# A change to a kernel

A Trainium2 kernel in raw Bass. Each change is traced through the code before it is run; then its result is given, and at the end why.

## The inputs

From the reference program:

~~~python
D_MODEL = 1024
BATCH = 1
SEQ = 512
DEPTH = 2
DEC_BATCH = 8
DEC_SEQ = 4
PAST_LEN = 1024
PAGE_SIZE = 128
N_MIXERS = 2
N_NSA = (DEPTH + 1) // 2
N_ML = DEPTH // 2
NSA_HEADS = 16
NSA_KV_HEADS = 4
NSA_HPG = NSA_HEADS // NSA_KV_HEADS
HEAD_DIM = D_MODEL // NSA_HEADS
CMP_LEN = 32
CMP_STRIDE = 16
CMP_HID = HEAD_DIM
SEL_BLK = 64
SEL_TOPK = 16
WINDOW = 512
Q_BLK = 128
FORCE_BONUS = 1e4
NSA_Q_W = NSA_HEADS * HEAD_DIM
NSA_KV_W = NSA_KV_HEADS * HEAD_DIM
NSA_IN = NSA_Q_W + 6 * NSA_KV_W + 3 * NSA_HEADS
ML_HEADS = 8
ML_DQK = D_MODEL // (2 * ML_HEADS)
ML_DV = D_MODEL // ML_HEADS
ML_CHUNK = 64
ML_QK_W = ML_HEADS * ML_DQK
ML_V_W = ML_HEADS * ML_DV
ML_IN = 2 * ML_QK_W + 2 * ML_V_W + 2 * ML_HEADS
D_FF = 4 * D_MODEL
CONV_W = 3
RMS_EPS = 1e-6
MASK_NEG = -1e30
kernel_name = "nsa_mlstm_hybrid_decode_step"
~~~

The reference program's inputs, by name, type and shape:

~~~text
x_prompt: float32 [1, 512, 1024]
x_sample: float32 [8, 4, 1024]
cache_nsa_kv: float32 [1, 80, 128, 4, 4, 64]
cache_nsa_win: float32 [1, 8, 512, 2, 4, 64]
state_mlstm_C: float32 [1, 8, 8, 128, 64]
state_mlstm_n: float32 [1, 8, 8, 64]
state_mlstm_m: float32 [1, 8, 8]
state_ffn_conv: float32 [2, 8, 2, 8192]
page_table: int32 [8, 8]
norm_g: float32 [2, 4, 1024]
w_nsa_in: float32 [1, 1024, 2608]
w_nsa_out: float32 [1, 1024, 1024]
w_cmp1: float32 [1, 2, 32, 64, 64]
w_cmp2: float32 [1, 2, 64, 64]
cmp_pos: float32 [1, 32, 2, 64]
w_ml_in: float32 [1, 1024, 3088]
b_ml_gate: float32 [1, 2, 8]
ml_head_norm: float32 [1, 1024]
w_ml_out: float32 [1, 1024, 1024]
w_ffn_up: float32 [2, 1024, 8192]
ffn_conv_w: float32 [2, 3, 8192]
ffn_conv_b: float32 [2, 8192]
w_ffn_down: float32 [2, 4096, 1024]
~~~

## The kernel

This version passes the check below. Parts that the changes do not touch are left out, as marked.

~~~python
from contextlib import ExitStack
import concourse.bass as bass
import numpy as np
from concourse import mybir
F32 = mybir.dt.float32
I32 = mybir.dt.int32
ALU = mybir.AluOpType
ACT = mybir.ActivationFunctionType
AX = mybir.AxisListType.X
P = 128
D = 1024
KT = D // P
SEQ = 512
NB, NS = 8, 4
SMP = NB * NS
T = SEQ + SMP
HALF = T // 2
# ... lines 18 to 21 left out
FLOOR = -1e26
PAST = 1024
PAGES, PAGE = 8, 128
HEADS, GROUPS, HPG, HD = 16, 4, 4, 64
# ... lines 26 to 29 left out
MLH, DQK, DV = 8, 64, 128
TILES = [(i * P, P) for i in range(SEQ // P)] + [(SEQ, SMP)]
# ... lines 32 to 79 left out
class Chain:
    def __init__(self, eng, sem, base=0):
        self.eng, self.sem, self.base, self.k = eng, sem, base, 0
    def link(self, ins):
        self.k += 1
        ins.then_inc(self.sem, 1)
        self.eng.wait_ge(self.sem, self.base + self.k)
# ... lines 87 to 90 left out
M_AO = M_AO0 + 8
M_DN = [M_AO + 8, 0]
M_MG = M_DN[0] + 16
M_ML = M_MG + 10
M_MV = M_ML + 8
M_MOG = M_MV + 10
M_MO0 = M_MOG + 8
# ... lines 98 to 108 stand in the diff
    return 2 + SUM_ORDER.index((idx, h))
W_Q, W_KV, W_AO = 0, 4, 10
W_ML = W_AO + 4 + 32
# ... lines 112 to 138 left out
def trunk(nc, A, O, at, n_const):
    ctx = ExitStack()
    with ctx:
        def sb(name, width, dt=F32, rows=P):
            return ctx.enter_context(nc.sbuf_tensor(name, [rows, width], dt))
        def sem(name):
            return ctx.enter_context(nc.semaphore(name))
        PS = ctx.enter_context(nc.psum_tensor("PS", [P, 8, 512], F32))
        XT = sb("XT", KT * T)[:, :].rearrange("p (k t) -> p k t", k=KT)
# ... lines 148 to 150 left out
        CONST = sb("CONST", n_const)
        ring = sb("ring", RING * SLOT)
        R = ring[:, :].rearrange("p (s k c) -> p s k c", s=RING, k=KT)
        NG = sb("NG", 64)
# ... lines 155 to 160 left out
        eps = sb("eps", 1)
        turn = sb("turn", 4)
        RT = sb("RT", T)
        RR = sb("RR", T)
        PT_I = sb("PT_I", PAGES * NB, I32, 1)
        ARENA = 30900
        arena = sb("arena", ARENA)
# ... lines 168 to 171 left out
        ident = CONST[:, at["ident"][0]:at["ident"][0] + P]
# ... lines 173 to 182 left out
        ZT = arena[:, ARENA - KT * T:ARENA].rearrange("p (k t) -> p k t", k=KT)
        SQ = arena[:, 0:KT * T].rearrange("p (k t) -> p k t", k=KT)
        a = area(0)
        KVP = a(4 * KVW, "p (i c) -> p i c", i=4)
        KVS = a(KVW)
# ... lines 188 to 194 left out
        BP = a(8)
        CJ = a(16 * 256, "p (l c) -> p l c", l=8)
        ct_at = a.place[0]
        CT = a(3 * 512, "p (s g c j) -> p s g c j", s=3, g=4, c=2)
# ... lines 199 to 205 left out
        BC = a(496, "p (s g i j) -> p s g i j", s=2, g=2, i=4)
        SB = a(4 * 512, "p (s c) -> p s c", s=4)
        PTS = a(4 * 512, "p (s c) -> p s c", s=4)
        ST = a(4 * 6, "p (s f g) -> p s f g", s=4, f=3)
# ... lines 210 to 221 left out
        ULS = f(64 * 16, "p (c r) -> p c r", c=64)
        ULP = f(64 * 2, "p (c r) -> p c r", c=64)
# ... lines 224 to 234 left out
        YS2 = [quad(arena[:, u0_ + i * 4 * HALF:u0_ + (i + 1) * 4 * HALF]) for i in range(4)]
        YS3 = [quad(HTF[:, i * 4 * HALF:(i + 1) * 4 * HALF]) for i in range(4)]
        YS4 = [[(0, quad(arena[:, u0_ + 16 * HALF:u0_ + 20 * HALF]))],
               [(0, quad(ring[:, SLOT:SLOT + 4 * HALF]))],
               [(0, quad(ring[:, SLOT + 4 * HALF:SLOT + 7 * HALF])),
                (3, quad(arena[:, free0 + 1536:free0 + 1536 + HALF]))],
               [(0, quad(arena[:, free0 + 1536 + HALF:free0 + 1536 + 3 * HALF])),
                (2, quad(CONST[:, P + 1536:P + 1536 + 2 * HALF]))]]
        def y_sum4(kg, k):
            for k0, ap in YS4[kg][::-1]:
# ... lines 245 to 252 stand in the diff
        s_ = area(0)
        WBK = [s_(1024, "p (i c) -> p i c", i=4) for _ in range(2)]
# ... lines 255 to 258 left out
        def rows_at(n, b):
            return CJ if b == 0 else (CJR if n == 0 else QT[:, :, 0:SEQ])
        KTW = [KTS[:, b, :, 0:SEQ] for b in range(2)]
        s_ = area(scratch_at)
        KTB = [s_(2048, "p (g t) -> p g t", g=2) for _ in range(2)]
        SP_ = s_(1664)
        QB = s_(4 * ROWS, "p (b g r) -> p b g r", b=2, g=2)
        KC2 = [KCT, s_(128, "p (g j) -> p g j", g=2)]
        VC2 = [VC, s_(256)]
        SST, SE = s_(12), s_(60)
# ... lines 269 to 271 left out
        QM = m_(4 * T, "p (n t) -> p n t", n=4)
        KM = m_(4 * T, "p (n t) -> p n t", n=4)
# ... lines 274 to 282 left out
        TK = m_(120, "p (i q h) -> p i q h", i=5, q=3)
# ... lines 284 to 286 left out
        MP, DC, GB, DCT = m_(12, rows=MLH), m_(12, rows=MLH), m_(2, rows=MLH), m_(8, rows=MLH)
# ... lines 288 to 290 left out
        def in_ring(n, rows=P):
# ... lines 292 to 298 left out
        N0 = in_ring(512, NB).rearrange("p (h d) -> p h d", h=MLH)
        EXS = in_ring(256, SMP).rearrange("p (h t) -> p h t", h=MLH)
# ... lines 301 to 306 stand in the diff
        s_sq, s_ss, s_rt, s_nrm = sem("s_sq"), sem("s_ss"), sem("s_rt"), sem("s_nrm")
        s_sqz, s_sqx = sem("s_sqz"), sem("s_sqx")
        s_dc, s_gth = sem("s_dc"), sem("s_gth")
        s_mm = sem("s_mm")
        s_qe, s_kve, s_ge, s_tk, s_tke = sem("s_qe"), sem("s_kve"), sem("s_ge"), sem("s_tk"), sem("s_tke")
        s_kvo, s_gso, s_gsi = sem("s_kvo"), sem("s_gso"), sem("s_gsi")
        s_z = sem("s_z")
        s_sil, s_sip, s_sie = sem("s_sil"), sem("s_sip"), sem("s_sie")
        s_pad, s_cvd, s_gel, s_y, s_ul = (sem(n) for n in ("s_pad", "s_cvd", "s_gel", "s_y", "s_ul"))
        s_pr, s_ev, s_ac, s_su, s_xs, s_c1, s_cva = (
            sem(n) for n in ("s_pr", "s_ev", "s_ac", "s_su", "s_xs", "s_c1", "s_cva"))
        s_ys, s_dp, s_da, s_de = (sem(n) for n in ("s_ys", "s_dp", "s_da", "s_de"))
# ... lines 319 to 322 left out
        s_rowe, s_tkm, s_tkv, s_ktm, s_kwv, s_rd = (
            sem(n) for n in ("s_rowe", "s_tkm", "s_tkv", "s_ktm", "s_kwv", "s_rd"))
        s_c0, s_c0t, s_c0e, s_n0t, s_qx = (sem(n) for n in ("s_c0", "s_c0t", "s_c0e", "s_n0t", "s_qx"))
        s_ma, s_md1, s_mex, s_md2, s_min, s_mi1, s_mit, s_md3, s_md4 = (
            sem(n) for n in ("s_ma", "s_md1", "s_mex", "s_md2", "s_min", "s_mi1", "s_mit", "s_md3", "s_md4"))
        s_ms, s_mrt, s_hv, s_mt, s_mo = (sem(n) for n in ("s_ms", "s_mrt", "s_hv", "s_mt", "s_mo"))
        s_kb, s_cu, s_cn, s_nu, s_nn, s_cst2 = (sem(n) for n in ("s_kb", "s_cu", "s_cn", "s_nu", "s_nn", "s_cst2"))
        s_cp, s_cpe, s_mlo, s_cso = (sem(n) for n in ("s_cp", "s_cpe", "s_mlo", "s_cso"))
        s_kvp, s_cjz, s_cjp = sem("s_kvp"), sem("s_cjz"), sem("s_cjp")
        s_cjl, s_slk, s_slv, s_wbk, s_wbv = ([sem(f"{n}{b}") for b in range(2)]
                                             for n in ("s_cjl", "s_slk", "s_slv", "s_wbk", "s_wbv"))
        s_bp, s_bpe, s_ctp, s_cte, s_cm, s_t1, s_t2, s_gl, s_kc, s_kce = (
# ... lines 335 to 347 stand in the diff
        def fill_names(n):
            first = [("a", n, 0, a_) for a_ in range(8)]
# ... lines 350 to 361 left out
        def turn_engines(name):
            kind = name[0]
# ... lines 364 to 375 left out
        def turned(a_, bank):
            for g2 in range(2):
                for l2 in range(2):
                    dst = CT[64 * l2:64 * l2 + 64, a_ % 3].rearrange("p g c j -> p g (c j)")[:, g2:4:2, :]
                    src = PS[64 * g2:64 * g2 + 64, bank, l2:512:2]
                    yield g2, dst, src.rearrange("p (g x) -> p g x", g=2)
        def turned_pair(t, bank):
            for g2 in range(2):
                for l2 in range(2):
                    dst = CT[64 * l2:64 * l2 + 64, t % 3].rearrange("p g c j -> p g (c j)")[:, g2:4:2, :]
# ... lines 386 to 450 left out
        def nsa_pe(pe):
            mm, tr = nc.tensor.matmul, nc.tensor.transpose
# ... lines 453 to 741 left out
        def nsa_act(act):
# ... lines 743 to 815 left out
            def second_batch(n, heads_of):
# ... lines 817 to 827 left out
                for c in range(2):
                    last = nc.scalar.activation(GL[:, c, :, 0:NCMP], T2[:, c, :, 0:NCMP], ACT.Gelu_apprx_tanh,
                                                bias=BP[:, c:c + 1])
# ... lines 831 to 860 left out
        def nsa_dve(dve, chain):
# ... lines 862 to 873 left out
            def joined(e8, e1):
                dve.wait_ge(s_cm, e8 + 8)
                for c in range(2):
                    last = v.tensor_copy(T1[0:HD, c, :, 0:NCMP],
                                         PS[HD:P, 2 + c, 0:256].rearrange("p (g j) -> p g j", g=4)[:, :, 1:64])
                last.then_inc(s_t1, 1)
                dve.wait_ge(s_t1, e1 + 1)
                for c in range(2):
                    last = v.tensor_tensor(T2[0:HD, c, :, 0:NCMP],
                                           PS[0:HD, 2 + c, 0:256].rearrange("p (g j) -> p g j", g=4)[:, :, 0:NCMP],
                                           T1[0:HD, c, :, 0:NCMP], ALU.add)
                last.then_inc(s_t2, 1)
# ... lines 886 to 899 left out
            fc = Chain(dve, s_nc)
# ... lines 901 to 907 left out
            def biased(p):
# ... lines 909 to 912 left out
                for g2 in range(2):
# ... lines 914 to 918 left out
                    bias = BC[:, n % 2, g2, i, :] if br == 0 else B2[:, n % 2, g2, (3 - i) * P:512]
                    v.tensor_tensor_reduce(out=SB[:, u % 4, 0:w], in0=PS[:, 2 * (p % 2) + g2, 0:w], in1=bias,
                                           scale=-1.0, scalar=-FLOOR, op0=ALU.add, op1=ALU.min,
# ... lines 922 to 935 left out
            def heads_out(n):
                dve.wait_ge(s_pv, 12 * (n + 1))
                v.tensor_copy(OT[:, n, 0:SEQ], PS[:, 6 + n % 2, :]).then_inc(s_ot, 1)
# ... lines 939 to 946 left out
                if p % 12 == 4 and p > 12 and p < NP:
                    heads_out(p // 12 - 1)
# ... lines 949 to 955 stand in the diff
                    return
                dve.wait_ge(s_jp, k + 1)
# ... lines 958 to 960 left out
                for g2, dst, src in turned_pair(t, k % 2):
                    if g2 == 1:
                        last = v.tensor_copy(dst, src)
                last.then_inc(s_jd, 1)
            def key_copy(n, b, q):
                k = TURN["k", n, b, q]
                dve.wait_ge(s_jp, k + 1)
                dst = KTB[b][:, q // 2, 0:512] if q < 4 else KTW[b][:, 0, :]
                v.tensor_copy(dst, PS[:, k % 2, :]).then_inc(s_jd, 1)
            def queries(p):
                if p >= 1:
                    dve.wait_ge(s_sqk, 3 * p)
                for gp in range(2):
                    for g2 in range(2):
                        g = 2 * gp + g2
                        rows = slice(64 * g2, 64 * g2 + 64)
                        dst = QB[rows, :, gp, :].rearrange("p b (s g h) -> p g h b s", s=NS, g=4)[:, g]
# ... lines 978 to 980 left out
            def batch_joined(n, b):
                dve.wait_ge(s_f1, 16 * n + 8 * b + 8)
                rows, other = (slice(0, HD), slice(HD, P))[::1 - 2 * b]
                part = lambda r, a, z: PS[r, 2:4, 0:256].rearrange("p c (g j) -> p c g j", g=4)[:, :, :, a:z]
# ... lines 985 to 1551 left out
        def ml_pool(pool):
            g = nc.gpsimd
            pool.wait_ge(s_row, 1)
            for w in range(17):
# ... lines 1556 to 1559 left out
                else:
                    c, hp = divmod(w - 1, 4)
                    n, t0, hs = P, c * P, slice(2 * hp, 2 * hp + 2)
# ... lines 1563 to 1602 left out
        def half(h):
            return slice(h * HALF, (h + 1) * HALF)
# ... lines 1605 to 1611 left out
        def halves(ap, n=T):
            return ap.rearrange("p (h c) -> p h c", h=2)
        @block.sync
        def _(sp):
# ... lines 1616 to 1666 left out
            def ffn_loads(l):
# ... lines 1668 to 1682 left out
                for d in range(FD):
                    if d < 3:
                        sp.wait_ge(s_pr, 7 * (FU * l + (30, 30, 32)[d]))
                    else:
                        sp.wait_ge(s_mm, M_DN[l] + d - 2)
                    sp.dma_start(R[:, DN_RING[d % 3]], w_dn[l][d % 4, :, :, (d // 4) * 256:(d // 4 + 1) * 256])\
                        .then_inc(s_dw[d % 3], 16)
            ffn_loads(0)
            ml_loads(sp, slot)
# ... lines 1692 to 1697 stand in the diff
            def arrived(k):
                pe.wait_ge(s_w[k % RING], loaded(k))
            def setup():
                pe.wait_ge(s_x, 48)
                for g in range(10):
                    i, hf = divmod(g, 2)
                    if g >= 8:
                        pe.wait_ge(s_xe, g - 7)
                    rows = TILES[i][1]
                    for q in range(4):
                        k = 4 * hf + q
# ... lines 1709 to 1723 left out
            def first_sum():
# ... lines 1725 to 1731 left out
                last.then_inc(s_ss, 1)
            def sum_one(bank, h, k, first, done):
                return mm(PS[:, bank, 0:HALF], ones[:, :], SQ[:, k, half(h)], start=first, stop=done)
            def z_sum(idx, h, bank):
                pe.wait_ge(s_gth, GTH_ORDER.index((idx, h)) + 1)
                sum_one(bank, h, 0, True, False)
                pe.wait_ge(s_sqz, SQZ0[idx] + 8 * h + 8)
                sum_one(bank, h, 7, False, True).then_inc(s_ss, 1)
            def z_sums(idx, banks):
                pe.wait_ge(s_gth, GTH_ORDER.index((idx, 0)) + 1)
                pe.wait_ge(s_sqz, SQZ0[idx] + 7)
# ... lines 1743 to 1750 stand in the diff
                    last = sum_one(bank, h, k, k == 0, k == KT - 1)
                if KT - 1 in ks:
                    last.then_inc(s_ss, 1)
            def chunk(bank, lhs, src, scaled=None):
                for k in range(KT):
                    if scaled is not None:
                        pe.wait_ge(s_nrm, scaled + k + 1)
                    for hf in range(2):
                        last = mm(PS[:, bank + hf, 0:HALF], lhs(k), src[:, k, hf * HALF:(hf + 1) * HALF],
# ... lines 1760 to 1808 left out
            def out_product(w0, idx, ready):
                for s, n in ready:
                    pe.wait_ge(s, n)
                for h in range(2):
                    for m in range(8):
# ... lines 1814 to 1819 left out
                        for k in range(KT):
                            last = mm(PS[:, m % 4, 0:HALF], R[:, r, k, (m % 2) * P:(m % 2 + 1) * P], OT[:, k, half(h)],
                                      start=(k == 0), stop=(k == KT - 1))
                        last.then_inc(s_mm, 1)
                        if h and m == 0:
                            z_sum(idx, 0, 4)
                        elif h and m == 3:
# ... lines 1827 to 1832 stand in the diff
                for t in range(8):
                    last = tr(PS[:, 1 + t // 4, (t % 4) * P:(t % 4 + 1) * P], SI[:, t, :], ident)
                last.then_inc(s_sip, 1)
                z_sum(1 + 4 * l, 1, 5)
                def product(bank, lhs, rhs, first, done):
                    for k in range(4):
                        last = mm(PS[:, bank, 0:HALF], lhs[:, k, :], rhs(k), start=(first and k == 0),
                                  stop=(done and k == 3))
# ... lines 1841 to 1846 left out
                for g in range(FU):
                    u = FU * l + g
                    bank = lambda j: (7 * g + j) % 8
# ... lines 1850 to 1857 left out
                    elif g == 0:
                        pe.wait_ge(s_nrm, normed(2 + 4 * l, 0) + 4)
                    product(bank(0), a11, b11, True, True).then_inc(s_pr, 1)
                    if g == 0:
                        pe.wait_ge(s_nrm, normed(2 + 4 * l, 0) + 8)
# ... lines 1863 to 1868 stand in the diff
                    else:
                        pe.wait_ge(s_xs, 4 * l + 1)
                    product(bank(1), s3, t3, True, True).then_inc(s_pr, 1)
                    pe.wait_ge(s_su, su + 2)
                    if g:
# ... lines 1874 to 1879 stand in the diff
                        product(bank(3), a12, b21, True, True).then_inc(s_pr, 1)
                    pe.wait_ge(s_su, su + 3)
                    if g:
# ... lines 1883 to 1897 stand in the diff
                    if cp == 0 and j == 0:
                        pe.wait_ge(s_ev, 7 * (u - 1))
                    elif cp == 0 and j <= 3:
                        pe.wait_ge(s_ac, 3 * (u - 1) + j)
                    elif cp == 0:
                        pe.wait_ge(s_ev, 7 * (u - 1) + (1, 2, 6)[j - 4])
                    elif cp == 1 and j == 0:
                        pe.wait_ge(s_ev, 7 * u)
                    else:
                        c, q = divmod(7 * cp + j - 8, 7)
# ... lines 1908 to 1912 left out
                for d, j in DN_ORDER:
# ... lines 1914 to 1929 left out
                    rhs = (lambda k: YT[:, 8 * kg + k, 0:HALF], lambda k: YT[:, 8 * kg + 4 + k, 0:HALF],
                           lambda k: YT[:, 8 * kg + 4 + k, HALF:T], lambda k: YS3[kg][:, k, :],
# ... lines 1932 to 1976 stand in the diff
            def first_squares():
                for c in range(4):
                    nc.scalar.activation(SQ[:, 2 * c:2 * c + 2, :], XT[:, 2 * c:2 * c + 2, :], ACT.Square).then_inc(s_sq, 1)
                act.wait_ge(s_ss, 1)
                nc.scalar.activation(halves(RT[:, :]), PS[:, 0:2, 0:HALF], ACT.Sqrt, bias=eps[:, 0:1],
                                     scale=1.0 / D).then_inc(s_rt, 1)
            def x_squares(idx, h, ks):
                for k in ks:
                    act.wait_ge(s_nrm, normed(idx - 1, h) + k + 1)
                    nc.scalar.activation(SQ[:, k, half(h)], XT[:, k, half(h)], ACT.Square).then_inc(s_sqx, 1)
            def root(idx, h, bank):
                act.wait_ge(s_ss, summed(idx, h))
                nc.scalar.activation(RT[:, half(h)], PS[:, bank, 0:HALF], ACT.Sqrt, bias=eps[:, 0:1],
                                     scale=1.0 / D).then_inc(s_rt, 1)
# ... lines 1991 to 1994 left out
            def out_copies(idx, m0):
# ... lines 1996 to 2012 left out
                for g in range(2):
                    copy(UB[:, 32 * g:32 * (g + 1), :].rearrange("p c r -> p (c r)"), PS[:, 1 + g, :]).then_inc(s_sie, 1)
                root(idx, 1, 5)
                x_squares(idx + 1, 1, range(8))
                root(idx + 1, 1, 7)
            def last_squares(l):
                c = 4 * l + 3
# ... lines 2020 to 2025 stand in the diff
                    if n == 0:
                        act.wait_ge(s_xe, 12)
                    nc.scalar.activation(halves(QT[:, n, :]), PS[:, 2 * (n % 4):2 * (n % 4) + 2, 0:HALF], ACT.Copy,
                                         scale=HD ** -0.5).then_inc(s_qe, 1)
                for i, (t0, rows) in enumerate(TILES):
                    act.wait_ge(s_mm, M_GATE + i + 1)
                    nc.scalar.activation(G[0:rows, i, :], PS[0:rows, (15 + i) % 8, 0:48], ACT.Sigmoid).then_inc(s_ge, 1)
            def ffn(l):
                cw = CW[:, :].rearrange("p (l j c) -> p l j c", l=2, j=3)
                cb = CB[:, :].rearrange("p (l c) -> p l c", l=2)
                def newest(g):
                    u = FU * l + g
                    for ag in range(2):
# ... lines 2039 to 2043 left out
                        nc.scalar.activation(CV[:, 2 * (g % 2) + ag, :], U[:, 2 * (g % 2) + ag, 2:562], ACT.Identity,
                                             bias=cb[:, l, n:n + 1], scale=cw[:, l, 2, n:n + 1]).then_inc(s_c1, 1)
# ... lines 2046 to 2060 left out
                for cp in range(4):
                    c = 4 * l + cp
                    if cp:
                        act.wait_ge(s_de, 7 * c)
                    else:
                        act.wait_ge(s_ev, 7 * FU * (l + 1))
                    if cp == 3:
                        act.wait_ge(s_mm, M_DN[l] + 13)
# ... lines 2069 to 2091 stand in the diff
            out_copies(1, M_AO0)
# ... lines 2093 to 2109 stand in the diff
            chain = Chain(dve, s_dc)
            def setup():
                for g in range(10):
                    i, hf = divmod(g, 2)
                    t0, rows = TILES[i]
                    dve.wait_ge(s_xp, g + 1)
                    v.tensor_copy(XT[:, 4 * hf:4 * hf + 4, t0:t0 + rows],
                                  PS[:, g % 8, :].rearrange("p (k t) -> p k t", k=4)[:, :, 0:rows]).then_inc(s_xe, 1)
                dve.wait_ge(s_xp, 11)
                v.tensor_copy(NG[:, :], PS[:, 2, 0:64])
# ... lines 2120 to 2146 left out
            def inverse(idx, h, cols):
                dve.wait_ge(s_rt, summed(idx, h))
                chain.link(v.reciprocal(RR[:, cols], RT[:, cols]))
            def joined(idx, cols):
                def join(k):
                    dve.wait_ge(s_dc, n0 + k + 1)
                    v.tensor_tensor(XT[:, k, cols], XT[:, k, cols], ZT[:, k, cols], ALU.add).then_inc(s_nrm, 1)
                n0 = chain.k
                for k in range(KT):
                    v.scalar_tensor_tensor(out=ZT[:, k, cols], in0=ZT[:, k, cols], scalar=gain(idx, k), in1=RR[:, cols],
                                           op0=ALU.mult, op1=ALU.mult).then_inc(s_dc, 1)
                    chain.k += 1
                    if k:
                        join(k - 1)
                join(KT - 1)
# ... lines 2162 to 2190 left out
            def project():
                m = 0
                for pr in range(3):
                    for i, (t0, rows) in enumerate(TILES):
                        dve.wait_ge(s_mm, M_KV + m + 1)
                        dst = KVP[:, i, pr * 512:(pr + 1) * 512] if i < 4 else KVS[0:SMP, pr * 512:(pr + 1) * 512]
# ... lines 2197 to 2250 left out
            def ffn(l):
                cw = CW[:, :].rearrange("p (l j c) -> p l j c", l=2, j=3)
                rest = HALF - SMP
                def second_half(dst, a_, b_):
                    tt(dst[:, 2 + HALF:2 + SEQ], a_[:, 0:rest], b_[:, 0:rest], add)
                    part = lambda ap: ap[:, rest:HALF].rearrange("p (b s) -> p b s", b=NB)
# ... lines 2257 to 2282 left out
                def convolved(g):
                    u = FU * l + g
                    for tap in (1, 0):
                        for ag in range(2):
# ... lines 2287 to 2292 left out
                            v.scalar_tensor_tensor(out=c, in0=U[:, 2 * (g % 2) + ag, tap:tap + 560],
                                                   scalar=cw[:, l, tap, n:n + 1], in1=c, op0=ALU.mult, op1=ALU.add)\
# ... lines 2295 to 2300 stand in the diff
                    tt(y[:, 0:SEQ], ca[:, 0:SEQ], cg[:, 0:SEQ], ALU.mult)
                    tt(y[:, SEQ:T].rearrange("p (b s) -> p b s", b=NB),
                       ca[:, 512:560].rearrange("p (b s) -> p b s", b=NB)[:, :, 2:6],
                       cg[:, 512:560].rearrange("p (b s) -> p b s", b=NB)[:, :, 2:6], ALU.mult).then_inc(s_y, 1)
# ... lines 2305 to 2324 left out
                def pair_out(cp):
# ... lines 2326 to 2338 left out
                    dve.wait_ge(s_de, 7 * c + 4)
                    tt(z1[:, HALF:T], p1, ps(2), add).then_inc(s_de, 1)
                    dve.wait_ge(s_mm, M_DN[l] + 4 * cp + 4)
                    tt(z2[:, 0:HALF], q7, ps(6), add).then_inc(s_de, 1)
                    dve.wait_ge(s_de, 7 * c + 7)
                    dve.sem_inc(s_z, 2)
                for d in range(3, FD + 1):
                    if d < FD:
                        for part in range(2):
                            weight_sums(l, FU + d, part)
                    if d == 15:
# ... lines 2350 to 2355 stand in the diff
            nsa_dve(dve, chain)
            dve.wait_ge(s_kvo, 16 * (1 + 2 * NB))
            before_ffn(0)
            ffn(0)
            before_ml()
# ... lines 2361 to 2368 stand in the diff
            g.memset(ones[:, :], 1.0)
            g.memset(eps[:, :], EPS).then_inc(s_cst, 1)
            pool.wait_ge(s_xe, 12)
            g.memset(CJ[:, :, :], 0.0).then_inc(s_cjz, 1)
            pool.wait_ge(s_kve, 15)
            kvo = O["nsa_kv_prompt"].rearrange("n b s c g d -> (n b s) (c g d)").rearrange("(i p) c -> p i c", p=P)
            for c in range(2):
                pool.dma_start(kvo[:, :, c * 512:(c + 1) * 512], KVP[:, :, c * 512:(c + 1) * 512]).then_inc(s_kvp, 16)
            pool.dma_start(O["nsa_win_prompt"].rearrange("n b s c g d -> (n b s) (c g d)")
                           .rearrange("(i p) c -> p i c", p=P), KVP[:, :, 1024:1536]).then_inc(s_kvp, 16)
            pool.dma_start(O["nsa_kv_sample"].rearrange("n b s c g d -> (n b s) (c g d)"), KVS[0:SMP, 0:1024])\
# ... lines 2380 to 2385 left out
            pool.dma_start(gsc[:, :], G[0:SMP, 4, :]).then_inc(s_gso, 16)
            pool.wait_ge(s_gso, 16)
            with nc.allow_non_contiguous_dma(reason="1536 gates change places"):
                for b in range(2):
                    for s in range(NS):
                        r0 = ROWS * b + HEADS * s
                        pool.dma_start(GS[r0:r0 + HEADS, 0:NP2, :],
                                       gsc.rearrange("(p b s) (h r) -> b s h p r", b=2, s=NS, r=3)[b, s]).then_inc(s_gsi, 16)
            for b in range(NB):
# ... lines 2395 to 2400 stand in the diff
                pool.wait_ge(s_sie, 2 * (l + 1))
                for g in range(FU):
# ... lines 2403 to 2409 left out
                    for ag in range(2):
                        n = g + 32 * ag
                        u = U[:, 2 * (g % 2) + ag, :]
                        pool.wait_ge(s_ev, 7 * k + 6 + ag)
# ... lines 2414 to 2420 stand in the diff
                sp_ = O["ffn_conv_prompt"][l, 0].rearrange("r (c q) -> r c q", q=P)
                for r in range(2):
                    pool.dma_start(sp_[r], SO[l][r:P:2, 1024:1152]).then_inc(s_soo, 16)
            ffn(0)
# ... lines 2425 to 2434 stand in the diff
INPUTS = ["x_prompt", "x_sample", "cache_nsa_kv", "cache_nsa_win", "state_mlstm_C", "state_mlstm_n", "state_mlstm_m",
          "state_ffn_conv", "page_table", "norm_g", "w_nsa_in", "w_nsa_out", "w_cmp1", "w_cmp2", "cmp_pos", "w_ml_in",
          "b_ml_gate", "ml_head_norm", "w_ml_out", "w_ffn_up", "ffn_conv_w", "ffn_conv_b", "w_ffn_down"]
OUTPUTS = [("y_prompt", (1, SEQ, D)), ("y_sample", (NB, NS, D)), ("nsa_kv_prompt", (1, 1, SEQ, 4, GROUPS, HD)),
# ... lines 2439 to 2443 left out
def kernel(**inputs):
# ... lines 2445 to 2451 left out
    O = {name: nc.dram_tensor(f"out_{name}", shape, F32, kind="ExternalOutput").ap() for name, shape in OUTPUTS}
# ... lines 2453 to 2455 left out
~~~

## The check

Each version is built for the chip and then run in the instruction-level simulator with its race detector on. The run must end, and the outputs must be finite and agree with the reference within bounds. A version can fail by a data race, a semaphore race, a deadlock, NaN or inf, wrong values, a read of memory that it has not written, or a refusal by the build. The simulator fills memory that was never written with NaN and refuses most reads of bytes that still belong to an earlier tile. The race detector takes semaphore waits and drains, with what follows from them, as order. Queue order serves between TensorE's matmuls and transposes, except in the row-tile case below; on another engine it does not order a compute instruction's write after an earlier compute instruction's read, whatever the distance. It also counts as data races, when nothing orders them, two engines on one PSUM bank and 32-partition quadrant, reads included; two matmuls from different row tiles of one tiling mode into one bank and quadrant; and two Pool instructions in which different Q7 cores both read or both write the same 16 partitions, the cores being counted from each operand's start partition. A wait on an engine's compute instruction covers its earlier compute instructions. Most reads of SBUF or PSUM bytes last written under another tensor's name are refused, padding included.

## Change 1, to the kernel above

~~~diff
--- before.py
+++ after.py
@@ -98,11 +98,12 @@
 M_MO = M_MO0 + 8
 M_DN[1] = M_MO + 8
 NRM_ORDER = [(1, 0), (2, 0), (1, 1), (2, 1), (3, 0), (4, 0), (3, 1), (4, 1), (5, 0), (6, 0), (5, 1), (6, 1), (7, 0)]
-SUM_ORDER = [(1, 0), (2, 0), (1, 1), (2, 1), (3, 0), (3, 1), (4, 0), (4, 1), (5, 0), (6, 0), (5, 1), (6, 1), (7, 0)]
+SUM_ORDER = [(1, 0), (2, 0), (1, 1), (2, 1), (3, 0), (3, 1), (4, 0), (4, 1), (5, 0), (6, 0), (5, 1), (6, 1), (7, 0), (7, 1)]
 GTH_ORDER = [(1, 0), (1, 1), (3, 0), (5, 0), (5, 1), (7, 0)]
 SQZ0 = {1: 0, 3: 16, 5: 23, 7: 39}
 SQX0 = {2: 0, 4: 16, 6: 32}
 Z0 = {1: 0, 3: 16, 5: 24, 7: 40}
+PIECES = [(i, hf) for hf in range(2) for i in range(5)]
 def normed(idx, h):
     return 8 + 8 * NRM_ORDER.index((idx, h))
 def summed(idx, h):
@@ -245,8 +246,10 @@
                 if k >= k0:
                     return ap[:, k - k0, :]
         SI = arena[:, KT * T:KT * T + 1024].rearrange("p (t q) -> p t q", t=8)
-        SO = [arena[:, c:c + 1152] for c in (16000, 18200)]
-        YR = arena[:, 13000:13000 + 5 * D].rearrange("p (i c) -> p i c", i=5)
+        SO = [arena[:, c:c + 1152] for c in (16000, 32 * T)]
+        XO = arena[:, 8704:8704 + 5 * D].rearrange("p (i c) -> p i c", i=5)
+        YR = arena[:, 4352:4352 + 5 * D].rearrange("p (i c) -> p i c", i=5)
+        RS = [RT[:, 0:5], RR[:, 0:5]]
         NP2 = NB // 2
         SELV = [ring[:, b * 2048:(b + 1) * 2048].rearrange("p (g c) -> p g c", g=PAGES) for b in range(2)]
         SELK = [ring[:, (2 + b) * 2048:(3 + b) * 2048].rearrange("p (g c) -> p g c", g=PAGES) for b in range(2)]
@@ -301,6 +304,7 @@
         SMS = in_ring(256, SMP).rearrange("p (h t) -> p h t", h=MLH)
         CO = KM[:, 0, 0:512].rearrange("p (n g d) -> p n g d", n=4, g=2)
         gsc = nc.dram_tensor("gate_scratch", (SMP, 48), F32, kind="Internal").ap()
+        xsc = nc.dram_tensor("residual_scratch", (T, D), F32, kind="Internal").ap()
         s_x, s_par, s_wg, s_w1, s_pt = sem("s_x"), sem("s_par"), sem("s_wg"), sem("s_w1l"), sem("s_pt")
         s_w = [sem(f"s_ring{i}") for i in range(RING)]
         s_cst, s_xp, s_xe = sem("s_cst"), sem("s_xp"), sem("s_xe")
@@ -335,13 +339,12 @@
             sem(n) for n in ("s_bp", "s_bpe", "s_ctp", "s_cte", "s_cm", "s_t1", "s_t2", "s_gl", "s_kc", "s_kce"))
         s_stg, s_qk, s_tt, s_ex, s_sc, s_tp, s_te, s_pv, s_ot, s_nc = (
             sem(n) for n in ("s_stg", "s_qk", "s_tt", "s_ex", "s_sc", "s_tp", "s_te", "s_pv", "s_ot", "s_nc"))
-        s_qb, s_sqk, s_snm, s_sex, s_pcn, s_at, s_ate, s_imp, s_ssc, s_spv, s_sc2 = (
-            sem(n) for n in ("s_qb", "s_sqk", "s_snm", "s_sex", "s_pcn", "s_at", "s_ate", "s_imp", "s_ssc", "s_spv",
-                             "s_sc2"))
+        s_qb, s_sqk, s_snm, s_sex, s_pcn, s_at, s_ate, s_imp, s_ssc, s_spv = (
+            sem(n) for n in ("s_qb", "s_sqk", "s_snm", "s_sex", "s_pcn", "s_at", "s_ate", "s_imp", "s_ssc", "s_spv"))
         s_jp, s_jd, s_ja, s_f1, s_jt, s_jo, s_gp, s_k2, s_kbd, s_kba, s_oc = (
             sem(n) for n in ("s_jp", "s_jd", "s_ja", "s_f1", "s_jt", "s_jo", "s_gp", "s_k2", "s_kbd", "s_kba", "s_oc"))
-        s_sop, s_soe, s_soo = sem("s_sop"), sem("s_soe"), sem("s_soo")
-        s_fp, s_fe, s_fo = sem("s_fp"), sem("s_fe"), sem("s_fo")
+        s_sop, s_soe, s_soo, s_zg, s_rr = (sem(n) for n in ("s_sop", "s_soe", "s_soo", "s_zg", "s_rr"))
+        s_fp, s_fo = sem("s_fp"), sem("s_fo")
         PAIRS = [(n, i, br) for n in range(8) for i in (0, 2, 3, 1) for br in range(3)]
         NP = len(PAIRS)
         KC0 = {0: 1600, 1: 0, 2: 1056}
@@ -949,7 +952,7 @@
             heads_out(7)
             chain.link(v.memset(QB, 0.0))
             dve.wait_ge(s_gsi, 128)
-            fc = Chain(dve, s_sc2)
+            fc = chain
             def chunk_copy(n, b, a_):
                 k = TURN["a", n, b, a_]
                 if turn_engines(("a", n, b, a_)) == "A":
@@ -1692,6 +1695,17 @@
             for k in range(4):
                 slot(W_MO + k, w_mo[:, :, k * 256:(k + 1) * 256])
             ffn_loads(1)
+            sp.wait_ge(s_mm, M_DN[1] + 15)
+            sp.wait_ge(s_gso, 48)
+            sp.dma_start(YR[:, 0:4, :], xsc[0:SEQ].rearrange("(i p) c -> p i c", p=P)).then_inc(s_gsi, 16)
+            sp.dma_start(YR[0:SMP, 4, :], xsc[SEQ:T]).then_inc(s_gsi, 16)
+            yp = O["y_prompt"][0].rearrange("(i p) c -> i p c", p=P)
+            for n, (i, hf) in enumerate(PIECES):
+                sp.wait_ge(s_nrm, normed(7, 0) + n + 1)
+                c = slice(hf * 512, (hf + 1) * 512)
+                dst = yp[i, :, c] if i < 4 else O["y_sample"].rearrange("b s c -> (b s) c")[:, c]
+                sp.dma_start(dst, YR[0:TILES[i][1], i, c]).then_inc(s_fo, 16)
+            sp.wait_ge(s_fo, 160)
         @block.tensor
         def _(pe):
             mm, tr = nc.tensor.matmul, nc.tensor.transpose
@@ -1743,8 +1757,7 @@
                 for h in range(2):
                     for k in (0, 6, 7):
                         last = sum_one(banks[h], h, k, k == 0, k == 7)
-                    if h or idx == 3:
-                        last.then_inc(s_ss, 1)
+                    last.then_inc(s_ss, 1)
             def x_sum(idx, h, bank, ks):
                 for k in ks:
                     pe.wait_ge(s_sqx, SQX0[idx] + 8 * h + k + 1)
@@ -1827,6 +1840,14 @@
                             x_sum(idx + 1, 0, 6, range(0, 3))
                         elif h and m == 4:
                             x_sum(idx + 1, 0, 6, range(3, 8))
+            def residual_out():
+                for n, (i, hf) in enumerate(PIECES):
+                    t0, rows = TILES[i]
+                    if n >= 5:
+                        pe.wait_ge(s_soe, n - 1)
+                    for q in range(4):
+                        last = tr(PS[0:rows, (1, 2, 4, 5, 6)[n % 5], q * P:(q + 1) * P], XT[:, 4 * hf + q, t0:t0 + rows], ident)
+                    last.then_inc(s_fp, 1)
             def ffn(l):
                 pe.wait_ge(s_z, Z0[1 + 4 * l] + 16)
                 pe.wait_ge(s_sil, 128 * (l + 1))
@@ -1863,6 +1884,9 @@
                         product(bank(3), a12, b21, True, True).then_inc(s_pr, 1)
                         x_sum(2 + 4 * l, 1, 7, range(KT))
                         pe.wait_ge(s_sie, 2 * (l + 1))
+                        if l:
+                            residual_out()
+                            pe.wait_ge(s_soe, 9)
                     pe.wait_ge(s_su, su + 1)
                     if g:
                         pe.wait_ge(s_ac, 3 * (u - 1) + 1)
@@ -1874,6 +1898,8 @@
                         pe.wait_ge(s_ac, 3 * (u - 1) + 2)
                     else:
                         pe.wait_ge(s_xs, 4 * l + 2)
+                    if l and g == 0:
+                        pe.wait_ge(s_soe, 10)
                     product(bank(2), a21, t1, True, True).then_inc(s_pr, 1)
                     if g:
                         pe.wait_ge(s_ac, 3 * (u - 1) + 3)
@@ -1883,15 +1909,21 @@
                         pe.wait_ge(s_ev, 7 * (u - 1) + 1)
                     else:
                         pe.wait_ge(s_xs, 4 * l + 3)
+                    if l and g == 0:
+                        pe.wait_ge(s_soe, 11)
                     product(bank(4), s2, t2, True, True).then_inc(s_pr, 1)
                     if g:
                         pe.wait_ge(s_ev, 7 * (u - 1) + 2)
                     else:
                         pe.wait_ge(s_xs, 4 * l + 4)
+                    if l and g == 0:
+                        pe.wait_ge(s_soe, 12)
                     product(bank(5), a22, t4, True, True).then_inc(s_pr, 1)
                     pe.wait_ge(s_su, su + 4)
                     if g:
                         pe.wait_ge(s_ev, 7 * (u - 1) + 6)
+                    if l and g == 0:
+                        pe.wait_ge(s_soe, 13)
                     product(bank(6), s4, b22, True, True).then_inc(s_pr, 1)
                 def bank_free(cp, j):
                     u = FU * (l + 1)
@@ -1932,45 +1964,75 @@
                            lambda k: YT[:, 8 * kg + k, HALF:T], lambda k: YS2[kg][:, k, :],
                            lambda k: y_sum4(kg, k))[j]
                     last = product((7 * cp + j) % 8, lhs, rhs, kg == 0, kg == 3)
+                    if l and (d, j) in ((14, 0), (14, 4), (15, 0)):
+                        state_part({(14, 0): 0, (14, 4): 1, (15, 0): 2}[d, j])
                     if j == 6:
                         last.then_inc(s_mm, 1)
                     elif kg == 3:
                         last.then_inc(s_dp, 1)
-            def state_rows(l):
-                pe.wait_ge(s_ul, 64 * (l + 1))
-                pe.wait_ge(s_da, 3 * (4 * l + 3) + 3)
+            def state_row(l, bank, t):
+                rows = ULS[:, 8 * t:8 * t + 8, :] if t < 8 else ULP
+                return tr(PS[:, bank, (t % 4) * P:(t % 4 + 1) * P], rows.rearrange("p c r -> p (c r)"), ident)
+            def state_rows():
+                pe.wait_ge(s_ul, 64)
+                pe.wait_ge(s_da, 3 * 3 + 3)
                 for t in range(9):
-                    rows = ULS[:, 8 * t:8 * t + 8, :] if t < 8 else ULP
-                    last = tr(PS[:, (4, 0, 1)[t // 4], (t % 4) * P:(t % 4 + 1) * P], rows.rearrange("p c r -> p (c r)"), ident)
+                    last = state_row(0, (4, 0, 1)[t // 4], t)
                 last.then_inc(s_sop, 1)
-            def turn_back():
-                pe.wait_ge(s_nrm, normed(7, 0) + 4)
-                pe.wait_ge(s_soe, 6)
-                for g in range(10):
-                    i, hf = divmod(g, 2)
-                    if g == 1:
-                        pe.wait_ge(s_nrm, normed(7, 0) + 8)
+            def state_part(part):
+                if part == 0:
+                    pe.wait_ge(s_ul, 128)
+                    pe.wait_ge(s_de, 7 * 6 + 7)
+                else:
+                    pe.wait_ge(s_soe, 13 + part)
+                for t in range(4 * part, min(4 * part + 4, 9)):
+                    last = state_row(1, 4, t)
+                last.then_inc(s_sop, 1)
+            def turn_piece(n, bank):
+                i, hf = PIECES[n]
+                t0, rows = TILES[i]
+                for q in range(4):
+                    last = tr(PS[0:rows, bank, q * P:(q + 1) * P], ZT[:, 4 * hf + q, t0:t0 + rows], ident)
+                last.then_inc(s_fp, 1)
+            def turn_roots(bank, tiles, done):
+                pe.wait_ge(s_rt, summed(7, done))
+                for i in tiles:
                     t0, rows = TILES[i]
-                    if g >= 8:
-                        pe.wait_ge(s_fe, g - 7)
-                    for q in range(4):
-                        last = tr(PS[0:rows, g % 8, q * P:(q + 1) * P], XT[:, 4 * hf + q, t0:t0 + rows], ident)
-                    last.then_inc(s_fp, 1)
+                    last = tr(PS[0:rows, bank, i:i + 1], RT[0:1, t0:t0 + rows], ident[0:1, 0:1])
+                last.then_inc(s_fp, 1)
+            def finish():
+                pe.wait_ge(s_soe, 16)
+                for n, bank in enumerate((4, 5, 0, 1, 6)):
+                    if n == 1:
+                        pe.wait_ge(s_da, 24)
+                    elif n == 4:
+                        pe.wait_ge(s_de, 7 * 7 + 1)
+                    turn_piece(n, bank)
+                z_sums(7, (2, 7))
+                turn_roots(3, (0, 1), 0)
+                turn_roots(2, (2, 3, 4), 1)
+                pe.wait_ge(s_zg, 2)
+                for n, bank in enumerate((7, 3, 2, 4, 5)):
+                    if n == 1:
+                        pe.wait_ge(s_rr, 1)
+                    elif n == 2:
+                        pe.wait_ge(s_rr, 2)
+                    elif n > 2:
+                        pe.wait_ge(s_nrm, normed(7, 0) + n - 2)
+                    turn_piece(5 + n, bank)
             setup()
             first_sum()
             project()
             nsa_pe(pe)
             out_product(W_AO, 1, ((s_ot, 8), (s_jd, TURN_D[-1]), (s_ja, TURN_A[-1])))
             ffn(0)
-            state_rows(0)
+            state_rows()
             z_sums(3, (5, 6))
             x_sum(4, 0, 7, range(KT))
             ml_pe(pe, x_sum)
             out_product(W_MO, 5, ML_READY)
             ffn(1)
-            state_rows(1)
-            z_sums(7, (5, 6))
-            turn_back()
+            finish()
         @block.scalar
         def _(act):
             copy = nc.scalar.copy
@@ -2020,6 +2082,8 @@
                 for k, h, n in ((6, 0, 1), (7, 1, 5), (6, 1, 6), (7, 0, 7)):
                     act.wait_ge(s_de, 7 * c + n)
                     nc.scalar.activation(SQ[:, k, half(h)], ZT[:, k, half(h)], ACT.Square).then_inc(s_sqz, 1)
+            def gained(k, cols):
+                return nc.scalar.activation(ZT[:, k, cols], ZT[:, k, cols], ACT.Copy, scale=NG[:, 56 + k:57 + k])
             def project():
                 for n in range(8):
                     act.wait_ge(s_mm, M_Q + n + 1)
@@ -2069,23 +2133,28 @@
                         for c2 in range(3):
                             nc.scalar.activation(SQ[:, 2 * c2:2 * c2 + 2, :], ZT[:, 2 * c2:2 * c2 + 2, :], ACT.Square)\
                                 .then_inc(s_sqz, 1)
+                        if l:
+                            for k in range(6):
+                                last = gained(k, slice(0, T))
+                            last.then_inc(s_zg, 1)
+                            for part in range(3):
+                                act.wait_ge(s_sop, part + 2)
+                                w = 512 if part < 2 else P
+                                copy(SO[1][:, 512 * part:512 * part + w], PS[:, 4, 0:w]).then_inc(s_soe, 1)
                     for j, dst in ((0, P1T[0]), (3, Q7T[0]), (4, P1T[1])):
                         act.wait_ge(s_dp, 6 * c + j + 1)
                         copy(dst, PS[:, (7 * cp + j) % 8, 0:HALF]).then_inc(s_da, 1)
                 last_squares(l)
-            def state_rows(l):
-                act.wait_ge(s_sop, l + 1)
+            def state_rows():
+                act.wait_ge(s_sop, 1)
                 for g in range(3):
                     w = 512 if g < 2 else P
-                    copy(SO[l][:, 512 * g:512 * g + w], PS[:, (4, 0, 1)[g], 0:w]).then_inc(s_soe, 1)
-            def turn_back():
-                for g in range(10):
-                    i, hf = divmod(g, 2)
+                    copy(SO[0][:, 512 * g:512 * g + w], PS[:, (4, 0, 1)[g], 0:w]).then_inc(s_soe, 1)
+            def residual_out():
+                for n, (i, hf) in enumerate(PIECES):
                     rows = TILES[i][1]
-                    act.wait_ge(s_fp, g + 1)
-                    copy(YR[0:rows, i, hf * 512:(hf + 1) * 512], PS[0:rows, g % 8, :]).then_inc(s_fe, 1)
-            act.wait_ge(s_cst, 1)
-            act.wait_ge(s_xe, 12)
+                    act.wait_ge(s_fp, n + 1)
+                    copy(XO[0:rows, i, hf * 512:(hf + 1) * 512], PS[0:rows, (1, 2, 4, 5, 6)[n % 5], :]).then_inc(s_soe, 1)
             first_squares()
             project()
             nsa_act(act)
@@ -2093,17 +2162,18 @@
             ffn(0)
             for h in range(2):
                 root(3, h, 5 + h)
-            state_rows(0)
+            state_rows()
             x_squares(4, 0, range(8))
             root(4, 0, 7)
             ml_act(act, x_squares, root)
             out_copies(5, M_MO0)
+            residual_out()
             ffn(1)
-            act.wait_ge(s_ss, summed(7, 0))
-            nc.scalar.activation(halves(RT[:, :]), PS[:, 5:7, 0:HALF], ACT.Sqrt, bias=eps[:, 0:1],
-                                 scale=1.0 / D).then_inc(s_rt, 1)
-            state_rows(1)
-            turn_back()
+            for k, h in ((6, 0), (7, 1), (6, 1), (7, 0)):
+                last = gained(k, half(h))
+            last.then_inc(s_zg, 1)
+            for h in range(2):
+                root(7, h, (2, 7)[h])
         @block.vector
         def _(dve):
             v = nc.vector
@@ -2295,6 +2365,8 @@
                                 .then_inc(s_cva if tap else s_cvd, 1)
                 def gated(g):
                     u = FU * l + g
+                    if l and g == 16:
+                        dve.wait_ge(s_gso, 48)
                     dve.wait_ge(s_gel, u + 1)
                     dve.wait_ge(s_cvd, 2 * u + 2)
                     ca, cg, y = CV[:, 2 * (g % 2), :], CV[:, 2 * (g % 2) + 1, :], YT[:, g, :]
@@ -2350,6 +2422,24 @@
                         gather_pairs(3 + 4 * l)
                     if d % 4 == 0:
                         pair_out(d // 4 - 1)
+            def finish():
+                dve.wait_ge(s_gsi, 160)
+                dve.wait_ge(s_fp, 16)
+                chain.link(v.reciprocal(RS[1][:, 0:2], PS[:, 3, 0:2]))
+                dve.sem_inc(s_rr, 1)
+                for n, (i, hf) in enumerate(PIECES):
+                    rows = TILES[i][1]
+                    if n == 2:
+                        dve.wait_ge(s_fp, 17)
+                        v.reciprocal(RS[1][:, 2:4], PS[:, 2, 2:4])
+                        chain.link(v.reciprocal(RS[1][0:SMP, 4:5], PS[0:SMP, 2, 4:5]))
+                        dve.sem_inc(s_rr, 1)
+                    if n >= 5:
+                        dve.wait_ge(s_fp, 13 + n)
+                    bank = (4, 5, 0, 1, 6, 7, 3, 2, 4, 5)[n]
+                    y = YR[0:rows, i, hf * 512:(hf + 1) * 512]
+                    v.scalar_tensor_tensor(out=y, in0=PS[0:rows, bank, :], scalar=RS[1][0:rows, i:i + 1], in1=y,
+                                           op0=ALU.mult, op1=ALU.add).then_inc(s_nrm, 1)
             setup()
             first_scaled()
             project()
@@ -2361,8 +2451,7 @@
             ml_dve(dve, chain)
             before_ffn(1)
             ffn(1)
-            inverse(7, 0, slice(0, T))
-            joined(7, slice(0, T))
+            finish()
         @block.gpsimd
         def _(pool):
             g = nc.gpsimd
@@ -2395,6 +2484,10 @@
                 pool.dma_start(wso[b, 0:WIN - NS, :], wsi[b, NS:WIN, :]).then_inc(s_kvo, 16)
             def ffn(l):
                 g_ = nc.gpsimd
+                if l:
+                    pool.wait_ge(s_soe, 13)
+                    pool.dma_start(xsc[0:SEQ].rearrange("(i p) c -> p i c", p=P), XO[:, 0:4, :]).then_inc(s_gso, 16)
+                    pool.dma_start(xsc[SEQ:T], XO[0:SMP, 4, :]).then_inc(s_gso, 16)
                 pool.wait_ge(s_nrm, normed(2 + 4 * l, 1) + 8)
                 nc.gpsimd.memset(U[:, :, 0:2], 0.0).then_inc(s_ubw, 1)
                 pool.wait_ge(s_ubw, l + 1)
@@ -2414,7 +2507,7 @@
                         g_.tensor_copy(ULS[:, n, :].rearrange("p (b r) -> p b r", b=NB),
                                        u[:, 514:562].rearrange("p (b s) -> p b s", b=NB)[:, :, 4:6])
                         g_.tensor_copy(ULP[:, n, :], u[:, 512:514]).then_inc(s_ul, 1)
-                pool.wait_ge(s_soe, 3 * (l + 1))
+                pool.wait_ge(s_soe, (3, 16)[l])
                 so = O["ffn_conv_sample"][l].rearrange("b r (t c q) -> c (b r) t q", c=8, q=P)
                 for c in range(8):
                     pool.dma_start(so[c], SO[l][16 * c:16 * c + 16, 0:1024].rearrange("p (t q) -> p t q", t=8)).then_inc(s_soo, 16)
@@ -2425,10 +2518,6 @@
             pool.wait_ge(s_soo, 160)
             ml_pool(pool)
             ffn(1)
-            pool.wait_ge(s_fe, 10)
-            pool.dma_start(O["y_prompt"][0].rearrange("(i p) c -> p i c", p=P), YR[:, 0:4, :]).then_inc(s_fo, 16)
-            pool.dma_start(O["y_sample"].rearrange("b s c -> (b s) c"), YR[0:SMP, 4, :]).then_inc(s_fo, 16)
-            pool.wait_ge(s_fo, 32)
             pool.wait_ge(s_soo, 320)
             pool.wait_ge(s_kvp, 48)
             pool.wait_ge(s_kvo, 16 * (1 + 2 * NB))
~~~

### Trace

1. The hunks, in order.
   - SUM_ORDER gains (7,1), and PIECES is new.
   - SO[1] moves to 32*T. XO is at 8704, YR at 4352, RS views RT and RR.
   - xsc is a DRAM scratch.
   - s_sc2 and s_fe go; s_zg and s_rr come. `fc = chain`.
   - SP gains the residual reload and the y stores.
   - `z_sums` increments on both halves.
   - PE gains `residual_out`, s_soe waits on banks 1, 2, 4, 5 and 6, `state_part`, and `finish`.
   - ACT gains `gained`, the state copies inside ffn, and `residual_out`. Its start and its end change.
   - DVE gains an s_gso wait in `gated` and a `finish` in place of `inverse` and `joined`.
   - Pool writes xsc and waits on s_soe 16. The y stores leave it.

2. PE `residual_out` banks. The banks are (1,2,4,5,6)[n%5]. Is a bank rewritten before its copy ends? Layer 0 leaves s_soe at 3. At n=5 the wait is s_soe 4, which is the copy of piece 0 from bank 1. At n=9 the wait is 8, the copy of piece 4. The product into bank 1 waits for 9, which is 3+6, piece 5 in bank 1. Banks 2, 4, 5 and 6 wait for 10, 11, 12 and 13. The counts match.

3. The xsc round trip. Pool waits s_soe 13, so XO is complete, and then raises s_gso from 16 to 48. SP waits s_gso 48 before it reads xsc and writes YR. YR spans 4352 to 9472 and XO spans 8704 to 13824, so 768 columns overlap, and s_gso 48 closes that overlap. s_gsi goes from 128 to 160, and DVE waits for 160. The stores are 10*16 = 160 on s_fo. These agree.

4. `finish` values. s_fp is 10 from the residual, 15 after five pieces, 16 and 17 after the root transposes, and 18 to 22 after the rest. DVE waits 16, 17, then 13+n, which is 18 at n=5 and 22 at n=9. Bank 7 is rewritten after `turn_roots(..., 1)` waited for the second root. Bank 3 waits s_rr 1 and bank 2 waits s_rr 2. Bank 4 waits s_nrm +1 (piece 0) and bank 5 waits +2 (piece 1). DVE raises s_rr 2 before it needs piece 5. No cycle appears.

5. State rows of layer 1. Part 0 raises s_sop to 2 and ACT waits part+2, so 2, 3, 4. ACT raises s_soe to 14, 15, 16, and PE waits 13+part, so 14 and 15, before it refills bank 4. `finish` waits 16. These match. The full positions of ULS and YT are set in left-out lines, so SO[1] at 17408 to 18560 cannot be fully placed.

6. The operands of `finish`. The `scalar_tensor_tensor` takes one tensor from PSUM and YR from SBUF, with a [P,1] scalar from RR. The Trainium skill's PSUM page allows one tensor input from PSUM on VectorE, so the form is legal. The 1-row transposes use `ident[0:1, 0:1]`, whose contraction of 1 matches RT[0:1].

7. ACT `gained` in place. The Squares read ZT[:, 0:6] and increment s_sqz. Then `gained(k, slice(0, T))` writes ZT[:, k] for k from 0 to 5. Is there a wait between them? The printed lines are the Squares, `if l:` and the `gained` loop. No `act.wait_ge(s_sqz, ...)` stands there. ACT queue order does not order a write after an earlier read for the detector. The same holds for the last four: `last_squares` reads ZT chunks 6 and 7, and `gained` then rewrites them. The s_de waits inside `last_squares` concern DVE, not the Squares. For k=7, h=0 the Square is immediately ahead of the gained group. This is an unordered read and write of ZT, a late data race in layer 1.

8. The start of ACT. The hunk that replaces `turn_back` also deletes two block-level lines, `act.wait_ge(s_cst, 1)` and `act.wait_ge(s_xe, 12)`. What stands after it is the `residual_out` definition and then directly `first_squares()`. Its first instruction is `nc.scalar.activation(SQ[:, 0:2, :], XT[:, 0:2, :], ACT.Square)`. Who writes XT? DVE `setup` does, with `v.tensor_copy(XT[:, 4 * hf:4 * hf + 4, ...]).then_inc(s_xe, 1)`, after `s_xp`, which PE raises after `pe.wait_ge(s_x, 48)`, three input loads. Could another wait on ACT cover it? The block prints only `copy = nc.scalar.copy` and function definitions before `first_squares()`. The `act.wait_ge(s_xe, 12)` inside `project` comes after it, and `act.wait_ge(s_ss, 1)` comes after the four Squares. Nothing holds the Squares back.

9. Following step 8 in time. ACT has no work before the Square and starts it at once. DVE cannot write XT until DMA loads have landed and PE has transposed. So all four Squares read XT columns that nobody has written. The simulator holds NaN there. SQ becomes NaN, and the sum over SQ would carry it into RT. The pair (ACT read, DVE write) is unordered too, so the same missing wait is also a race once DVE writes. The eps read follows s_ss, and any s_cst wait on that path is in left-out lines.

10. Removal of s_sc2. `fc = chain` makes the links count on s_dc through one Chain object, so k stays consistent with the final `chain` users. `inverse` and `joined` for index 7 are gone and `finish` uses the same object. The links hidden between are not printed.

11. Weighing. The counts of the new tail agree. Two faults stand: the ZT overwrite on ACT (late) and the lost s_xe wait (the first ACT instruction). The second is met first on every schedule, because it is on the first ACT instruction and `gained` comes late on the same engine; the load path takes far longer than starting an ungated activation. The expected first report is a read of XT before any write. A race report on the same bytes is the close alternative.

Verdict before the run: it reads memory that it has not written, or goes out of bounds (chance of passing: 2 in 100).

### Result

The version read memory that it had not written, or went out of bounds.

~~~text
RuntimeError: Attempt to read data for sbuf tensor XT (id: 6) accessed memory that's uninitialized
~~~

## Trying a fix

Step 8 found it: the uninitialized "sbuf tensor XT (id: 6)" is what `first_squares()` reads once `act.wait_ge(s_cst, 1)` and `act.wait_ge(s_xe, 12)` are gone. The `s_xe` wait must return; the patch restores both. Step 7's unordered overwrites of ZT by `gained` need waits on `s_sqz`.

~~~diff
--- before.py
+++ after.py
@@ -2135,4 +2135,5 @@
                                 .then_inc(s_sqz, 1)
                         if l:
+                            act.wait_ge(s_sqz, SQZ0[7] + 3)
                             for k in range(6):
                                 last = gained(k, slice(0, T))
@@ -2156,4 +2157,6 @@
                     act.wait_ge(s_fp, n + 1)
                     copy(XO[0:rows, i, hf * 512:(hf + 1) * 512], PS[0:rows, (1, 2, 4, 5, 6)[n % 5], :]).then_inc(s_soe, 1)
+            act.wait_ge(s_cst, 1)
+            act.wait_ge(s_xe, 12)
             first_squares()
             project()
@@ -2170,4 +2173,5 @@
             residual_out()
             ffn(1)
+            act.wait_ge(s_sqz, SQZ0[7] + 7)
             for k, h in ((6, 0), (7, 1), (6, 1), (7, 0)):
                 last = gained(k, half(h))
~~~

The restored waits hold the first Squares until XT and eps are written. `SQZ0[7]` is 39; three Squares bring `s_sqz` to 42 and the four of `last_squares` to 46, so both new waits are met by earlier ACT instructions and cannot deadlock. The counts of the new tail agree. The risk is a hidden fault in the placement of SO[1], XO or YR over tensors set in left-out lines. Chance of passing: 77 in 100.

The patched version stopped with an error in the simulator.

~~~text
RuntimeError: Attempt to update semaphore #128 s_gsi but it's being used by a software dma
~~~

### A second try, on top of the first

The read of XT is no longer reported; the first fault is gone and one it hid now shows. The message names `s_gsi`, #128, as used by a software DMA. Pool's eight gate copies raise it through `pool.dma_start` to 128, the count DVE awaits. Change 1 lets SP raise the same semaphore with its two reloads of YR from `xsc`, which are hardware-queue DMAs, and has DVE wait for 160. The repair can count the reloads on a semaphore that no Pool DMA raises. `s_fo` serves: its Pool stores were removed, and its printed increments now come only from SP. The reloads bring it to 32, DVE waits for 32, and the ten stores bring it to 32 + 160 = 192. `s_gso` stays on Pool DMAs only.

~~~diff
--- before.py
+++ after.py
@@ -1698,6 +1698,6 @@
             sp.wait_ge(s_mm, M_DN[1] + 15)
             sp.wait_ge(s_gso, 48)
-            sp.dma_start(YR[:, 0:4, :], xsc[0:SEQ].rearrange("(i p) c -> p i c", p=P)).then_inc(s_gsi, 16)
-            sp.dma_start(YR[0:SMP, 4, :], xsc[SEQ:T]).then_inc(s_gsi, 16)
+            sp.dma_start(YR[:, 0:4, :], xsc[0:SEQ].rearrange("(i p) c -> p i c", p=P)).then_inc(s_fo, 16)
+            sp.dma_start(YR[0:SMP, 4, :], xsc[SEQ:T]).then_inc(s_fo, 16)
             yp = O["y_prompt"][0].rearrange("(i p) c -> i p c", p=P)
             for n, (i, hf) in enumerate(PIECES):
@@ -1706,5 +1706,5 @@
                 dst = yp[i, :, c] if i < 4 else O["y_sample"].rearrange("b s c -> (b s) c")[:, c]
                 sp.dma_start(dst, YR[0:TILES[i][1], i, c]).then_inc(s_fo, 16)
-            sp.wait_ge(s_fo, 160)
+            sp.wait_ge(s_fo, 192)
         @block.tensor
         def _(pe):
@@ -2428,5 +2428,5 @@
                         pair_out(d // 4 - 1)
             def finish():
-                dve.wait_ge(s_gsi, 160)
+                dve.wait_ge(s_fo, 32)
                 dve.wait_ge(s_fp, 16)
                 chain.link(v.reciprocal(RS[1][:, 0:2], PS[:, 3, 0:2]))
~~~

All printed increments of `s_fo` now belong to SP. The store increments cannot blur DVE's wait for 32: each store waits for `s_nrm`, which DVE raises in `finish` only after that wait. No semaphore is added, so their total is unchanged. What remains is a fault later in the tail, or an overlap of YR, XO or SO[1] with areas placed in left-out lines. Chance of passing: 80 in 100.

The patched version passed the check.

The run confirms the restored waits and the reloads' move to `s_fo` together; no run tested the `s_cst` wait or the two `s_sqz` waits alone, and the patched version was not run on a chip. The patch cures both reported faults and keeps the change. Its wait for `SQZ0[7] + 7` holds the first of the last four `gained` until all four Squares end, which is more than it needs; a wait inside that loop, one count per chunk, would do.

## Why change 1 failed

The rule that decides the first fault comes from the code and the Trainium skill's overview of the architecture: engines run in parallel and only semaphores order them. The message does not name the reading instruction; the first Square is the likely reader. Before the change, the `s_xe` wait protected this read, and the `s_cst` wait ordered the memset of `eps` directly before its use as bias.

The second fault has its own rule. The Trainium skill's DMA page calls a DMA issued from the Pool queue software-generated and one issued from SP hardware-generated, and asks for a dedicated semaphore. The simulator refused an update of `s_gsi` because a software DMA uses it. The message does not name the updater; the two SP reloads are the only printed ones outside Pool. Before the change, the printed increments of that semaphore came from Pool's gate copies alone.

On a chip the same order would square whatever SBUF held, and the first normalisation would use wrong sums, so harm is expected (not run). Such a chip run need give no error message.

The trace in hindsight. Step 8 decided the first run, by reading two deleted block-level lines at the edge of the hunk and finding nothing before `first_squares()`. Step 9's path of NaN through SQ into RT did not come about: the simulator refused the read itself. Step 11's choice between a race report and an uninitialized read is settled by the message. The recount holds: `s_soe` 3 + 10 = 13, then 16; `s_fp` 22; overlap 9472 - 8704 = 768 columns.

Step 3 checked only the counts on `s_gsi`, from 128 to 160, and not which engines' DMAs raise it; the second run showed that sharing to be a fault. Step 11, with its two faults, missed it too. In the patched version the count that VectorE awaits is `s_fo` 32.

Step 7's fault, `gained` overwriting ZT after unordered Squares, was reported by no run. The patched version closes it with waits for 39 + 3 = 42 and 39 + 7 = 46. Steps 5, 9 and 10 left placement, the `s_cst` wait and the links partly on left-out lines.

To carry over. When a change replaces a nested function at the end of an engine's definitions, check whether block-level waits just after it were deleted too, and find what now orders that engine's first read after its writer. When it adds a DMA to an existing semaphore, check which queues' DMAs already raise that semaphore, not only the count.
